# A change to a kernel

A Trainium2 kernel in Tile. Each change is traced through the code before it is run; then its result is given, and at the end why.

## The inputs

From the reference program:

~~~python
D_MODEL = 1024
BATCH = 1
SEQ = 1024
DEPTH = 1
HEAD_DIM = 64
NA_HEADS = 8
NA_WIDTH = NA_HEADS * HEAD_DIM
NA_KH = 8
NA_KW = 16
GRID_W = 64
SWA_Q_HEADS = 8
SWA_KV_HEADS = 2
SWA_WIDTH = SWA_Q_HEADS * HEAD_DIM
SWA_KV_WIDTH = SWA_KV_HEADS * HEAD_DIM
SWA_WINDOW = 128
SWA_BLOCK = 128
ROPE_THETA = 10000.0
MIX_WIDTH = NA_WIDTH + SWA_WIDTH
LN_EPS = 1e-5
MASK_VALUE = -1e30
SECTION_WIDTHS = (NA_WIDTH, NA_WIDTH, NA_WIDTH, NA_WIDTH, SWA_WIDTH, SWA_KV_WIDTH, SWA_KV_WIDTH, SWA_WIDTH)
IN_WIDTH = sum(SECTION_WIDTHS)
SPLIT_POINTS = tuple(sum(SECTION_WIDTHS[:i + 1]) for i in range(len(SECTION_WIDTHS) - 1))
DEEPNORM_ALPHA = (2.0 * DEPTH) ** 0.25
DEEPNORM_BETA = (8.0 * DEPTH) ** -0.25
kernel_name = "hymba_natten_swa_deepnorm_encoder"
_drawn_inputs = setup_inputs
def setup_inputs(seed: int = 0) -> dict:
    key = jax.random.key(seed)
    k_x, k_in, k_rpb, k_sink, k_out, k_g, k_b = jax.random.split(key, 7)
    x = jax.random.normal(k_x, (BATCH, SEQ, D_MODEL), jnp.float32)
    col_scale = jnp.concatenate([
        jnp.ones((2 * NA_WIDTH,), jnp.float32),
        jnp.full((NA_WIDTH,), DEEPNORM_BETA, jnp.float32),
        jnp.ones((NA_WIDTH + SWA_WIDTH + SWA_KV_WIDTH,), jnp.float32),
        jnp.full((SWA_KV_WIDTH,), DEEPNORM_BETA, jnp.float32),
        jnp.ones((SWA_WIDTH,), jnp.float32),
    ])
    w_in = jax.random.normal(k_in, (DEPTH, D_MODEL, IN_WIDTH), jnp.float32) * (D_MODEL ** -0.5) * col_scale
    rel_pos_bias = 0.02 * jax.random.normal(k_rpb, (DEPTH, NA_HEADS, 2 * NA_KH - 1, 2 * NA_KW - 1), jnp.float32)
    sink_logits = 0.5 * jax.random.normal(k_sink, (DEPTH, SWA_Q_HEADS), jnp.float32)
    w_out = jax.random.normal(k_out, (DEPTH, MIX_WIDTH, D_MODEL), jnp.float32) * (MIX_WIDTH ** -0.5) * DEEPNORM_BETA
    ln_gain = 1.0 + 0.02 * jax.random.normal(k_g, (DEPTH, D_MODEL), jnp.float32)
    ln_bias = 0.02 * jax.random.normal(k_b, (DEPTH, D_MODEL), jnp.float32)
    return {"x": x, "w_in": w_in, "rel_pos_bias": rel_pos_bias, "sink_logits": sink_logits,
            "w_out": w_out, "ln_gain": ln_gain, "ln_bias": ln_bias}
def setup_inputs(seed=0):
    import zlib
    import numpy as np
    out = dict(_drawn_inputs(seed))
    spreads = {}
    factors = {'rel_pos_bias': 64.0, 'sink_logits': 64.0, 'ln_gain': 7.316, 'ln_bias': 7.415}
    for name, (base, spread) in spreads.items():
        noise = np.random.default_rng([zlib.crc32(name.encode()), seed]).standard_normal(out[name].shape)
        drawn = base * np.exp(spread * noise) if base else spread * noise
        out[name] = __import__('jax').numpy.asarray(drawn.astype(out[name].dtype))
    for name, factor in factors.items():
        out[name] = (out[name] * factor).astype(out[name].dtype)
    return out
~~~

## The kernel

This version passes the check below. Parts that the changes do not touch are left out, as marked.

~~~python
from contextlib import ExitStack
import concourse.bass as bass
import concourse.tile as tile
from concourse import mybir
from concourse.masks import make_identity
F32 = mybir.dt.float32
F32R = mybir.dt.float32r
F16 = mybir.dt.float16
I32 = mybir.dt.int32
BF16 = mybir.dt.bfloat16
AF = mybir.ActivationFunctionType
ALU = mybir.AluOpType
S = 1024
D = 1024
HD = 64
GW = 64
ROWS = 16
KT = D // 128
ALPHA = 2.0 ** 0.25
EPS = 1e-5
NEG = -1e30
PSCALE = 2.0 ** 14
MSCALE = 2.0 ** -44
QSCALE = 2.0 ** -15
LTT, LPP, BP, BH, BR, ND, NA, NX, F1 = 1, 6, 2, 9, 5, 1, 1, 6, 0.2
NSPLIT, NP = 6, 2
ORDER = ["zb0", "z0", "zb1", "kb", "qb0", "z1", "qb1", "zb2", "qb2", "k0", "qb3", "zb3", "q0", "k1", "q1",
         "k2", "q2", "z2", "k3", "q3", "z3"]
NPRO = 6
NS = 21 - NPRO
NR = 8
FILL = ORDER[NPRO:]
FILL_AT = [0, 8, 17, 25, 33, 41, 49, 57, 66, 74, 81, 89, 97, 105, 112, 121, 123.5, 126, 128, 131, 136]
ZTAG = {"z3": "zv", "zb3": "zc", "z2": "zs", "zb1": "zd", "zb2": "ze"}
KO = (2, 3, 4, 5, 6, 7, 0, 1)
X1_AT = ((0,), (1,), (2,), (3, 4), (5,), (6, 7), (), ())
Z3_END = 119
WIN_AT = [186, 202, 218, 234]
VA_AT = [46, 49, 52, 55]
VA_STEP = [(0, 1, 1), (0, 1, 3), (1, 0, 1), (1, 0, 3)]
WO_TAG = ("wor", "wor", "raw", "raw") + ("wr",) * 5 + ("wor", "wor", "raw", "raw", "raw", "wr", "wr")
WO_SCAN = ((9, 2), (12, 4), (10, 6), (13, 8), (14, 10), (15, 13))
WO_PREV = {15: ("s", 9), 0: ("s", 10), 1: ("s", 15), 2: ("s", 12), 3: ("s", 13), 11: ("s", 14)}
WO_SCALE = 55
M_AT = [105, 112, 118, 120]
WO_AT = [67, 71, 75, 79, 84, 88, 93, 98]
WO_LD = [16, 22, 19, 25, 36, 39, 42, 45, 48, 112, 116, 28, 130, 130, 130, 130]
WP = 256
WIN0 = (0, 8, 24, 40)
WINW = (24, 32, 32, 24)
NROW = (11, 12)
NKEY = tuple(12 * w for w in WINW)
BOFF = (0, 23 * WINW[0], 23 * WINW[0], 23 * (WINW[0] + WINW[1]))
BTOT = 23 * (WINW[0] + WINW[1] + WINW[3])
ROPE_PERM = list(range(0, 16)) + list(range(32, 48)) + list(range(16, 32)) + list(range(48, 64))
SWAP = list(range(16, 32)) + list(range(0, 16))
def hybrid_block(ctx, tc, xT, x, wt, wv, wo, bias, sink, gain, lbias, cos, sin, bmask, out):
    nc = tc.nc
    PS = bass.MemoryType.PSUM
    const = ctx.enter_context(tc.tile_pool(name="const", bufs=1))
    big = ctx.enter_context(tc.tile_pool(name="big", bufs=8))
    wp = ctx.enter_context(tc.tile_pool(name="wp", bufs=3))
    zp = ctx.enter_context(tc.tile_pool(name="zp", bufs=1))
    dram = ctx.enter_context(tc.tile_pool(name="dram", bufs=1, space=bass.MemoryType.DRAM))
    ps2 = ctx.enter_context(tc.tile_pool(name="ps2", bufs=2, space=PS))
    ps1 = ctx.enter_context(tc.tile_pool(name="ps1", bufs=1, space=PS))
    def bank(tag):
        bufs = {"pj": 2, "s": 4, "t": 2}[tag]
        return (ps1 if bufs == 1 else ps2).tile([128, 512], F32, tag=tag, name=f"ps_{tag}", bufs=bufs)
    vd = dram.tile([4, S, 256], F16, name="vd")
    vwin = [dram.tile([4, ROWS, WINW[b] * 256], F16, name=f"vwin{b}") for b in range(4)]
    taken = [0]
    def big_tile(name, shape=(128, 2, 512), dt=F32R):
        n = taken[0]
        taken[0] += 1
        tag = "big" if n < 8 or 16 <= n < 24 or n >= 32 + NS else "big2"
        return big.tile(list(shape), dt, tag=tag, name=name)
    xh, xl, x16h, x16l = {}, {}, {}, {}
    for half in range(2):
        for k in range(KT):
            t = big_tile(f"x{half}{k}", dt=F32 if half else F32R)
            xh[half, k], xl[half, k] = t[:, 0, :], t[:, 1, :]
    zt = {}
    def zslot(name, tag="z"):
        return zp.tile([128, S], F32, tag=tag, name=name, bufs=3 if tag == "z" else 1)
    identf = const.tile([128, 128], F32, name="identf")
    make_identity(nc, identf)
    vb = zp.tile([128, 8, 2, 2, HD], F16, tag="zv", name="vb", bufs=1)
    vsc = const.tile([128, 1], F32, name="vsc")
    vrs = const.tile([128, 1], F32, name="vrs")
    zc = const.tile([128, 3], F32, name="zc")
    zi = const.tile([128, 2], F32, name="zi")
    mc = const.tile([128, 1], F32, name="mc")
    wom = const.tile([128, 16], F32, name="wom")
    wog = const.tile([128, 1], F32, name="wog")
    wos = const.tile([128, 1], F32, name="wos")
    yc = const.tile([128, 1], F32, name="yc")
    invt = const.tile([128, 2], F32, name="invt")
    NT = len(ORDER)
    unit = const.tile([128, 2], F32, name="unit")
    runit = const.tile([128, 2], F32, name="runit")
    xrs, xsc, wvs = unit[:, 0:1], runit[:, 0:1], runit[:, 1:2]
    vdq = const.tile([128, 1], F32, name="vdq")
    NW = NPRO + 1
    wm = const.tile([128, 2 * NPRO + NS], F32, name="wm")
    wg = const.tile([128, NW], F32, name="wg")
    wsc = const.tile([128, NW], F32, name="wsc")
    inv = const.tile([128, NW], F32, name="inv")
    sg = const.tile([128, 3], F32, name="sg")
    rsg = const.tile([128, 1], F32, name="rsg")
    junk = zp.tile([128, 2048], BF16, tag="ze", name="junk", bufs=1)
    warm = const.tile([128, 128], F16, name="warm")
    nc.vector.memset(warm, 0.0)
    ones = const.tile([128, 128], BF16, name="ones")
    nc.vector.memset(ones, 2.0 ** -13)
    bm = const.tile([128, 384], F32, name="bm")
    sk = const.tile([128, 8], F32, name="sk")
    nsk = const.tile([128, 8], F32, name="nsk")
    raws, parts, tiles = {}, {}, {}
    def stk(kind):
        if kind == "q":
            return tiles["kq"].tile([128, S], F16, tag="qs", name="qs", bufs=4)
        return tiles["kq"].tile([128, S], F16, tag="ks", name="ks", bufs=8)
    ENG = ("act", "dve", "pool", "sp")
    queues = {e: [] for e in ENG}
    clock = {"step": None}
    class Op:
        def __init__(self, eng, fn, deps, prio):
            self.eng, self.fn, self.deps, self.step = eng, fn, [d for d in deps if d is not None], None
            self.prio, self.born, self.lag = prio, clock["step"], 2 if eng == "sp" else 0
        def emit(self):
            self.fn()
            self.step = -1 if clock["step"] is None else clock["step"]
    def enq(eng, fn, *deps, prio=1, after=0):
        op = Op(eng, fn, deps, prio)
        if clock["step"] is not None:
            queues[eng].append(op)
        elif after:
            events.setdefault(ran[0] + after, []).append(op.emit)
        else:
            op.emit()
        return op
    ran, events = [0], {}
    def pop(eng, n, top=1, same=False):
        q = queues[eng]
        ready = [op for op in q if op.prio <= top and all(
            d.step is not None and d.step + d.lag < clock["step"] + (same and op.prio == 0 and d.eng == "act") for d in op.deps)]
        for op in sorted(ready, key=lambda op: op.prio)[:n]:
            q.remove(op)
            op.emit()
    def need(*ops):
        for op in ops:
            if op.step is None:
                need(*op.deps)
                queues[op.eng].remove(op)
                op.emit()
    NH = 2 * len(ORDER)
    NL = NH - 2 * NR
    def w_load(m):
        if m < NL:
            raw = wp.tile([128, 4, 128], F32, tag="wr", name=f"wr{m}", bufs=5)
            nc.sync.dma_start(raw, wt[m // 2, m % 2])
            raws[m] = raw
    def w_split(m):
        if m >= NH:
            return
        def hi():
            h = wp.tile([128, 4, 128], F16, tag="wh", name=f"wh{m}", bufs=4)
            l = wp.tile([128, 4, 128], F16, tag="wl", name=f"wl{m}", bufs=4)
            parts[m] = (h, l)
            nc.scalar.activation(h, raws[m], AF.Copy, scale=scale)
        def lo():
            h, l = parts[m]
            raw = raws.pop(m)
            nc.gpsimd.tensor_scalar(raw, raw, scale, 1.0, op0=ALU.mult, op1=ALU.mult)
            nc.gpsimd.tensor_sub(l, raw, h)
        g = min(m // 2, NPRO)
        scale = wsc[:, g:g + 1]
# ... lines 179 to 184 left out
    def w_scan(m):
        nc.scalar.activation(junk[:, :512], raws[m].rearrange("p k c -> p (k c)"), AF.Abs, accum_out=wm[:, m:m + 1])
# ... lines 187 to 189 left out
        ps = bank("t")
# ... lines 191 to 212 left out
    def own(kind, p, j):
        if (kind, p, j) not in stks:
            stks[kind, p, j] = stk(kind)
        return stks[kind, p, j]
    def split_hl(h, l, src, scaled, eng):
        def hi():
            if scaled:
                nc.scalar.activation(h(), src, AF.Copy, scale=QSCALE)
            else:
                nc.scalar.copy(h(), src)
        def lo():
            if scaled:
                nc.vector.scalar_tensor_tensor(l(), src, QSCALE, h(), op0=ALU.mult, op1=ALU.subtract)
            else:
                (nc.gpsimd if eng == "pool" else nc.vector).tensor_sub(l(), src, h())
        return hi, lo
    def split_q(p, half, src, dep=None):
        sl = slice(512 * half, 512 * half + 512)
        ops = []
# ... lines 232 to 240 left out
        return ops
    def split_k(p, half, src, dep=None):
        sl = slice(512 * half, 512 * half + 512)
        ops = []
# ... lines 245 to 250 left out
            def dup_(w, j=j, a=a, o=o):
                t = own(w, p, j)
                nc.gpsimd.tensor_copy(t[o, sl], t[a, sl])
# ... lines 254 to 260 left out
    def rope(ps, half):
        live = clock["step"] is not None
        sl = slice(512 * half, 512 * half + 512)
        eng, mul = ("pool", nc.gpsimd) if live else ("dve", nc.vector)
        raw = tiles["ap"].tile([128, 512], F32, tag="va", name="rp_raw", bufs=6)
        sw = tiles["ap"].tile([128, 512], F32, tag="va", name="rp_sw", bufs=6)
        o1 = enq("act", lambda: nc.scalar.activation(raw, ps, AF.Copy, scale=QSCALE), prio=0)
        o2 = enq("dve", lambda: nc.vector.stream_shuffle(sw, raw, SWAP), o1, after=2)
        o3 = enq(eng, lambda: mul.tensor_mul(raw, raw, tiles["cos"][:, sl]), o2, after=3)
        o4 = enq(eng, lambda: mul.tensor_mul(sw, sw, tiles["sin"][:, sl]), o2, after=3)
        o5 = enq(eng, lambda: mul.tensor_add(raw, raw, sw), o3, o4, after=4)
        return raw, o1, o5
# ... lines 273 to 300 left out
    def z_col(e):
        i = 0 if e in (4, 0, 5) else 1 if e == 1 else 2
        return zc[:, i:i + 1]
    groups = []
    def new_group():
        if len(groups) >= 2:
            need(*groups[-2])
        return bank("pj")
# ... lines 309 to 336 left out
    def run_to(c):
        while ran[0] < c:
            pump(1)
            ran[0] += 1
            for fn in events.pop(ran[0], ()):
                fn()
    def pump(n):
        while n > 0 and fill:
            try:
                next(fill[0])
                n -= 1
            except StopIteration:
                fill.pop(0)
    ordered = ExitStack()
    with ExitStack() as vctx:
        vp = vctx.enter_context(tc.tile_pool(name="vp", bufs=2))
        vw = vctx.enter_context(tc.tile_pool(name="vw", bufs=1))
        wvh, wvl = [], []
        wvm = vw.tile([128, KT], F32, name="wvm")
        ps = bank("t")
        for _ in range(26):
            nc.tensor.matmul(ps[:, :128], warm, warm, start=True, stop=True)
        wraw, xraw, nst = {}, {}, [0]
        def wv_stage(k):
            nst[0] += 1
            return vp.tile([128, 640], F32, tag=("wvr", "vt")[(nst[0] - 1) // 3 % 2], name="wvraw", bufs=3)
        def load_x(half, k, cuts=(0, 512)):
            raw = xraw[k] = vp.tile([128, 512], F32, tag="xr", name="xraw", bufs=4)
            for a, b in zip(cuts, cuts[1:]):
                nc.sync.dma_start(raw[:, a:b], xT[half, k, :, a:b])
                yield
            for a, b in zip(cuts, cuts[1:]):
                (nc.scalar.copy if len(cuts) == 2 else nc.vector.tensor_copy)(xh[half, k][:, a:b], raw[:, a:b])
                yield
            for a, b in zip(cuts, cuts[1:]):
                nc.vector.tensor_sub(xl[half, k][:, a:b], raw[:, a:b], xh[half, k][:, a:b].bitcast(F32))
                yield
        def load_wv(k, cuts=(0, 640)):
            raw = wraw[k] = wv_stage(k)
            for a, b in zip(cuts, cuts[1:]):
                nc.sync.dma_start(raw[:, a:b], wv[k, :, a:b])
                yield
            h = vw.tile([128, 640], F32R, name=f"wvh{k}")
            l = vw.tile([128, 640], F32R, name=f"wvl{k}")
            wvh.append(h)
            wvl.append(l)
            for a, b in zip(cuts, cuts[1:]):
                nc.scalar.copy(h[:, a:b], raw[:, a:b])
                yield
            for a, b in zip(cuts, cuts[1:]):
                (nc.gpsimd if k >= 6 else nc.vector).tensor_sub(l[:, a:b], raw[:, a:b], h[:, a:b].bitcast(F32))
                yield
        def first_tiles():
            xr = vp.tile([128, 512], F32, tag="xr", name="xraw", bufs=4)
            wr = wv_stage(0)
            h = vw.tile([128, 640], F32R, name="wvh0")
            l = vw.tile([128, 640], F32R, name="wvl0")
            wvh.append(h)
            wvl.append(l)
            for a in (0, 256):
                if a == 0:
                    nc.sync.dma_start(wr[:, :320], wv[0, :, :320])
                nc.sync.dma_start(xr[:, a:a + 256], xT[0, 0, :, a:a + 256])
            nc.sync.dma_start(wr[:, 320:], wv[0, :, 320:])
            xa, xb = xh[0, 0], xl[0, 0]
            for a in range(2):
                xs, ws = slice(256 * a, 256 * a + 256), slice(320 * a, 320 * a + 320)
                nc.scalar.copy(h[:, ws], wr[:, ws])
                nc.vector.tensor_copy(xa[:, xs], xr[:, xs])
                nc.vector.tensor_sub(xb[:, xs], xr[:, xs], xa[:, xs].bitcast(F32))
                nc.vector.tensor_sub(l[:, ws], wr[:, ws], h[:, ws].bitcast(F32))
        def wv_sum(k):
            nc.scalar.activation(junk[:, :640], wvh[k].bitcast(F32), AF.Abs, accum_out=wvm[:, k:k + 1])
        def interleave(*gens):
            gens = list(gens)
            while gens:
                gens = [g for g in gens if next(g, g) is not g]
        def v_mms(ps, t, a, k, passes=(0, 1, 2)):
            ts = slice(128 * (t % 4), 128 * (t % 4) + 128)
            cs = slice(320 * a, 320 * a + 320)
            for i in passes:
                if t < 4:
                    lh, rh = ((xh[0, k], wvh[k]), (xl[0, k], wvh[k]), (xh[0, k], wvl[k]))[i]
                else:
                    (xa, xb), (wa, wb) = (x16h[1, k], x16l[1, k]), wv16[k]
                    lh, rh = ((xa, wa), (xb, wa), (xa, wb))[i]
                ko = KO if t >= 4 else range(KT)
                nc.tensor.matmul(ps[:, :320], lh[:, ts], rh[:, cs],
                                 start=(k == ko[0] and i == 0), stop=(k == ko[-1] and i == 2))
        AXX = mybir.AxisListType.X
        xm = const.tile([128, 16], F32, name="xm")
        def x_max(half, k):
            i = 8 * half + k
            nc.vector.tensor_reduce(xm[:, i:i + 1], xh[half, k] if half else xh[half, k].bitcast(F32), axis=AXX, op=ALU.max,
                                    apply_absolute_value=True)
        def x1_load(k):
            nc.sync.dma_start(xh[1, k], xT[1, k])
        least = vw.tile([32, 2], F32, name="least")
        nc.gpsimd.memset(least[:, 0:1], 2.0 ** -16)
        nc.gpsimd.memset(least[:, 1:2], 2.0 ** -30)
        def scales():
            g2 = vw.tile([128, 2], F32, name="g2")
            ta, tb = (vw.tile([128, 2, 32], F32, name=f"t{n}") for n in "ab")
            m4 = vw.tile([32, 2, 4], F32, name="m4")
# ... lines 441 to 452 left out
        wq = [zslot(f"wq{i}") for i in range(3)] + [zslot("wq3", "zc"), zslot("wq4", "zs"), zslot("wq5", "zd")]
        wq = [t.bitcast(F16)[:, 640 * i:640 * i + 640] for t in wq for i in range(3)]
        wv16 = [(wq[2 * k], wq[2 * k + 1]) for k in range(KT)]
        def wv_again(k):
            wraw[k] = wv_stage(k)
            nc.sync.dma_start(wraw[k], wv[k])
        def wv_hi(k):
            nc.scalar.activation(wv16[k][0], wraw[k], AF.Copy, scale=wvs)
        def wv_lo(k):
            h, l = wv16[k]
            nc.vector.scalar_tensor_tensor(l, wraw.pop(k), wvs, h, op0=ALU.mult, op1=ALU.subtract)
            if k in (2, 3):
                wv_again(k - 2)
        def x0_again(k):
            xraw[k] = vp.tile([128, 512], F32, tag="xr", name="xraw2", bufs=4)
            nc.sync.dma_start(xraw[k], xT[0, k])
        def x16_part(half, k):
            raw = xh[1, k] if half else xraw.pop(k)
            if (half, k) not in x16h:
                for j in (k // 2,) if half else (2, 3, 0, 1):
                    t = big_tile(f"xf{half}{2 * j}", (128, 2, 2, 512), F16)
                    for i in range(2):
                        x16h[half, 2 * j + i], x16l[half, 2 * j + i] = t[:, i, 0, :], t[:, i, 1, :]
            h, l = x16h[half, k], x16l[half, k]
            nc.scalar.activation(h, raw, AF.Copy, scale=xsc)
            nc.vector.scalar_tensor_tensor(l, raw, xsc, h, op0=ALU.mult, op1=ALU.subtract)
            if not half and k >= 4:
                x0_again(k - 4)
        v32 = [vw.tile([128, 640], F32, name=f"v32_{t}") for t in range(8)]
        vm = vw.tile([128, 8], F32, name="vm")
        def v_out(ps, t, a, eng="act"):
            cs = slice(320 * a, 320 * a + 320)
            if t >= 4:
                nc.scalar.activation(v32[t][:, cs], ps[:, :320], AF.Copy, scale=vdq)
            else:
                (nc.scalar.copy if eng == "act" else nc.vector.tensor_copy)(v32[t][:, cs], ps[:, :320])
        def v_max(t):
            nc.vector.tensor_reduce(vm[:, t:t + 1], v32[t], axis=AXX, op=ALU.max, apply_absolute_value=True)
        tags = ("pj", "pj", "s", "s", "t", "t", "s", "s")
        banks = [bank(t) for t in tags]
        ordered.enter_context(tc.manual_schedule())
        first_tiles()
        interleave(load_x(0, 1), load_wv(1))
        for k in range(KT):
            if k + 2 < KT:
                gens = load_x(0, k + 2), load_wv(k + 2)
                for i in range(2):
                    for g in gens:
                        next(g)
            for j in X1_AT[k]:
                x1_load(j)
            wv_sum(k)
# ... lines 505 to 510 left out
            for a in range(2):
                for ts in ((0, 1), (2, 3)) if k == 0 else ((0, 1, 2, 3),) if k < KT - 1 else ((0,), (1,), (3,), (2,)):
                    for ps in (0,), (1,), (2,):
                        for t in ts:
                            v_mms(banks[2 * t + a], t, a, k, ps)
        x_max(0, 7)
        x_max(1, 6)
        x_max(1, 7)
        scales()
        for m in range(5):
            w_load(m)
        nc.sync.dma_start(bm, bmask)
        nc.sync.dma_start(sk, sink)
        def ahead(i):
            if i < KT:
                k = KO[i]
                wv_hi(k)
                x16_part(1, k)
                wv_lo(k)
        wv_hi(KO[0])
        x16_part(1, KO[0])
        for i, eng in ((0, "act"), (2, "act"), (6, "dve"), (1, "dve"), (3, "act"), (7, "act")):
            v_out(banks[i], i // 2, i % 2, eng)
        wv_lo(KO[0])
        ahead(1)
        v_out(banks[4], 2, 0)
        ahead(2)
        v_out(banks[5], 2, 1)
        nc.vector.tensor_mul(vdq, unit[:, 0:1], unit[:, 1:2])
        part = {i: bank(tags[i]) for i in (0, 1, 2, 3, 6, 7)}
        for i, k in enumerate(KO):
            ahead(i + 3)
            if 1 <= i < 5:
                w_scan(i - 1)
            if i >= 3:
                x16_part(0, (i + 1) % KT)
            for ps in ((0,), (1,), (2,)) if i < 2 else ((0, 1, 2),):
                for a in range(2):
                    for t in (0, 1, 3):
                        v_mms(part[2 * t + a], 4 + t, a, k, ps)
            if i in (4, 6):
                w_scale(i // 2 - 2)
# ... lines 553 to 555 left out
        def sum_load(i):
            if i < NS:
                sums[i] = big_tile(f"ws{i}", (128, 2, 4, 128), F32)
                nc.sync.dma_start(sums[i], wt[NPRO + i].rearrange("h p k c -> p h k c"))
        for i in range(4):
            sum_load(i)
        for t in (0, 1, 3):
            for a in range(2):
                v_out(part[2 * t + a], 4 + t, a)
        nc.vector.tensor_scalar_mul(nsk, sk, -1.0)
        for a in range(2):
            ps = bank(tags[4 + a])
            for k in KO:
                v_mms(ps, 6, a, k)
# ... lines 570 to 580 left out
        v_max(6)
        def table_load(nm, src, tag):
            tiles[nm] = zslot(nm, tag)
            nc.sync.dma_start(tiles[nm], src)
        vg = vw.tile([128, 1], F32, name="vg")
        def v_scale():
            nc.vector.tensor_reduce(vg, vm, axis=AXX, op=ALU.max)
            ps = bank("s")
            nc.tensor.transpose(ps[:, :128], vg.to_broadcast([128, 128]), identf)
            nc.vector.tensor_reduce(vg, ps[:, :128], axis=AXX, op=ALU.max)
            nc.vector.tensor_scalar_max(vg, vg, 2.0 ** -100)
            nc.vector.tensor_scalar(vg.bitcast(I32), vg.bitcast(I32), 0x7F800000, None, op0=ALU.bitwise_and)
            nc.vector.tensor_scalar_mul(vsc, vg, 2.0 ** -14)
            nc.vector.reciprocal(vrs, vsc)
            nc.vector.tensor_scalar_mul(vsc, vsc, 1.0 / PSCALE)
        vts = {}
        def v_part(t):
            if t > 0:
                vt, v3 = vts.pop(t - 1)
                nc.vector.scalar_tensor_tensor(vt[:, :, 1, :], v3, vrs, vt[:, :, 0, :], op0=ALU.mult, op1=ALU.subtract)
                nc.vector.tensor_copy(vb[:, t - 1], vt[:, 8:10])
                nc.sync.dma_start(
                    vd[:, 128 * (t - 1):128 * t, :].rearrange("q p e -> p q e"),
                    vt[:, 0:8].rearrange("p (q h) i e -> p q (h i e)", h=2))
            if t < 8:
                vt = vp.tile([128, 10, 2, HD], F16, tag=("vt", "wvr")[t % 2], name=f"vt{t}", bufs=3)
                v3 = v32[t].rearrange("p (h e) -> p h e", e=HD)
                nc.scalar.activation(vt[:, :, 0, :], v3, AF.Copy, scale=vrs)
                vts[t] = vt, v3
        def sum_w(i):
            t, c = sums[i].rearrange("p h k c -> p (h k c)"), 2 * NPRO + i
            if i >= NS - NR:
                for h in range(2):
                    raws[2 * (NPRO + i) + h] = sums[i][:, h]
            if i not in (1, 4, 7):
                nc.scalar.activation(junk[:, :1024], t, AF.Abs, accum_out=wm[:, c:c + 1])
            else:
                nc.vector.tensor_reduce(wm[:, c:c + 1], t, axis=AXX, op=ALU.add, apply_absolute_value=True)
            sum_load(i + 4)
        def at(c, fn, *a):
            events.setdefault(c, []).append(lambda: fn(*a))
        at(16, v_scale)
        at(20, table_load, "cos", cos, "zc")
# ... lines 624 to 628 left out
        at(219, w_scale, NPRO)
        fill.extend(project(n) for n in ORDER[:NPRO])
        run_to(100)
    rawp = ctx.enter_context(tc.tile_pool(name="rawp", bufs=3, reuse_waits="tile"))
    actx = ExitStack()
    tiles["kq"] = actx.enter_context(tc.tile_pool(name="kq", bufs=4, reuse_waits="tile"))
    ap = actx.enter_context(tc.tile_pool(name="ap", bufs=3, reuse_waits="tile"))
    tiles["ap"] = ap
    va = {}
    def window(b):
        bulk["last"] = bulk["step"]
        nc.sync.dma_start(vwin[b], vd.rearrange("q (r c) e -> q r (c e)", c=GW)[
            :, :, 256 * WIN0[b]:256 * (WIN0[b] + WINW[b])])
    def gather_v(p, b):
        w = WINW[b]
        t = ap.tile([128, 4, 256], F16, tag="va", name=f"va{p}_{b}", bufs=6)
        bulk["last"] = bulk["step"]
        nc.sync.dma_start(t[:4 * w], vwin[b][p].rearrange("(g i) (c e) -> (i c) g e", g=4, e=256))
        va[p, b] = t
    def unit_list():
        us = []
        for p in range(4):
            for j in range(2):
                for i in range(8):
                    us.append(("b", p, j, i, i % 2 == 1))
        for p in range(4):
            for j in range(2):
                for b in range(4):
                    for half in range(2):
                        us.append(("a", p, j, (b, half), half == 1))
        return us
    units = unit_list()
    split = [ap.tile([128, 3, 2, 128], F16, name=f"split{i}", bufs=1) for i in range(NSPLIT)]
    sns = [ap.tile([128, 388], F32, name=f"sn{i}", bufs=1) for i in range(2)]
    for t in split:
        nc.gpsimd.memset(t, 0.0)
    LD = 7
    bulk = {"last": None, "step": None}
    st = {}
    on = {}
    def geom(u):
        g, p, j, t, _ = u
        if g == "a":
            b, half = t
            w = WINW[b]
            return NKEY[b], [4 * w] * 3
        lo, hi = max(t - 1, 0), min(t + 2, 8)
        return 128 * (hi - lo), [128] * (hi - lo)
    def stage_load(u, i):
        g, p, j, t, _ = u
        n, _c = geom(u)
        if g == "a":
            b, half = t
            if half == 0 and b != 2:
                bulk["last"] = clock["step"] + 1
                bt = ap.tile([128, 23 * WINW[1]], F32, tag="bs", name="bias", bufs=BR)
                o, m = BOFF[b], 23 * WINW[b]
                nc.sync.dma_start(bt[:, :m], bias[2 * p + j, :, o:o + m])
                bv = bt[:, :m]
                ld = Op("sp", None, [], 1)
                ld.step = i
                op = enq("pool", lambda: nc.gpsimd.tensor_scalar(bv, bv, rsg, -1.0, op0=ALU.mult, op1=ALU.mult),
                         ld, prio=0)
                st["bias"] = bt, op
            o = 11 * WINW[b] * half
            st[u, "b"] = st["bias"][0][:, o:o + NROW[half] * WINW[b]], st["bias"][1]
    def stage_qk(u):
        g, p, j, t, _ = u
        n, _c = geom(u)
        ps = bank("s")
        m, end = n, 384
        if g == "a":
            b, half = t
            m, end = NROW[half] * WINW[b], 384 if half else 384 - WINW[1]
            q = stks["q", p, j][:, 512 * half + 128 * b:512 * half + 128 * b + 128]
            sl = [stks[w, p, j].rearrange("p (r c) -> p r c", c=GW)[
                :, 4 * half:4 * half + NROW[half], WIN0[b]:WIN0[b] + WINW[b]] for w in ("kh", "kl")]
            bias_t, op = st.pop((u, "b"))
            need(op)
            init = 3e38
        else:
            q = stks["q", f"b{p}", j][:, 128 * t:128 * t + 128]
            lo = max(t - 1, 0) * 128
            kv = p // 2
            sl = [stks[w, "b", kv][:, lo:lo + n] for w in ("kh", "kl")]
            bias_t = bm[:, 128 if t == 0 else 0:(128 if t == 0 else 0) + n]
            h = 2 * p + j
            init = nsk[:, h:h + 1]
        nc.tensor.matmul(ps[:, :m], q, sl[0], start=True, stop=False)
        nc.tensor.matmul(ps[:, :m], q, sl[1], start=False, stop=True)
        s0 = sns[units.index(u) % 2]
        sn = s0[:, end - m:]
        if g == "b" and t < 2:
            nc.vector.tensor_copy(s0[:, 384:385], nsk[:, h:h + 1])
        elif units.index(u) == 64:
            nc.vector.memset(s0[:, 384 - WINW[1]:384], -NEG)
        nm = ap.tile([128, 1], F32, tag="nm", name="nm", bufs=6)
        c = min(p, 1) if g == "b" else 2
        nc.vector.tensor_tensor_reduce(sn[:, :m], ps[:, :m], bias_t, sg[:, c:c + 1], init,
                                       op0=ALU.add, op1=ALU.min, accum_out=nm)
        st[u, "sn"] = sn
        st[u, "ps"] = ps
        st[u, "nm"] = nm
    def stage_exp(u):
        n, _c = geom(u)
        m = n + 1 if u[0] == "b" else n
        sn, nm = st.pop((u, "sn")), st.pop((u, "nm"))
        pt = st.pop((u, "ps"))
        k = units.index(u) % 4
        if k == 0:
            st["sm"] = ap.tile([128, 4], F32, tag="sm", name="sm", bufs=4)
        sm = st["sm"]
        st[units.index(u) // 4, "sm"] = sm
        nc.scalar.activation(pt[:, :m], sn[:, :m], AF.Exp, bias=nm, scale=-1.0, accum_out=sm[:, k:k + 1])
        st[u, "p"] = pt
    def stage_tr(u):
        g, p, j, t, _ = u
        n, ch = geom(u)
        pt = st.pop((u, "p"))
        c, m = ch[0], len(ch)
        hl = split[units.index(u) % NSPLIT]
        src = pt[:, :n].rearrange("p (k c) -> p k c", c=c)
        nc.scalar.activation(hl[:, :m, 0, :c], src, AF.Copy, scale=PSCALE)
        nc.vector.scalar_tensor_tensor(hl[:, :m, 1, :c], src, PSCALE, hl[:, :m, 0, :c],
                                       op0=ALU.mult, op1=ALU.subtract)
        tr = ap.tile([128, 6, 128], F16, tag="tr", name="tr", bufs=BH)
        nc.sync.dma_start(tr[:, :2 * m, :], hl[:, :m].rearrange("p k i c -> p (k i c)"), transpose=True)
        st[u, "tr"] = tr
    def quad(q):
        g, p, j, t, _ = units[4 * q]
        return g, p, j, t // 4 if g == "b" else t[0] // 2
    def stage_pv(q):
        ps = st[q, "o"] = bank("t")
        for m in range(4):
            u = units[4 * q + m]
            g, p, j, t, _ = u
            n, ch = geom(u)
            tr = st.pop((u, "tr"))
            c = ch[0]
            mms = []
            for i in range(len(ch)):
                if g == "a":
                    b, half = t
                    v = [va[p, b][:c, i + half, 128 * j + 64 * e:128 * j + 64 * e + 64] for e in range(2)]
                else:
                    v = [vb[:, max(t - 1, 0) + i, p // 2, e, :] for e in range(2)]
                ph, pl = tr[:c, 2 * i, :], tr[:c, 2 * i + 1, :]
                mms += [(ph, v[0]), (ph, v[1]), (pl, v[0])]
            for i, (a, b_) in enumerate(mms):
                nc.tensor.matmul(ps[:, HD * m:HD * m + HD], a, b_, start=(i == 0), stop=(i == len(mms) - 1))
    def stage_on(q):
        g, p, j, h = quad(q)
        ps = st.pop((q, "o"))
        ri = ap.tile([128, 4], F32, tag="ri", name="ri", bufs=4)
        nc.vector.reciprocal(ri, st.pop((q, "sm")))
        if j == 0:
            on[g, p, h] = ap.tile([128, 4, 2, HD], F32, tag="on", name="on", bufs=2)
        nc.vector.tensor_mul(on[g, p, h][:, :, j, :], ps[:, :4 * HD].rearrange("p (m e) -> p m e", e=HD),
                             ri.unsqueeze(2).to_broadcast([128, 4, HD]))
    def stage_ot(q):
        g, p, j, h = quad(q)
        if j == 0:
            return
        need(*stk_ops.get(f"zb{p}" if g == "b" else f"z{p}", ()))
        ps = bank("t")
        o = on.pop((g, p, h))
        for i in range(4):
            nc.tensor.transpose(ps[:, 128 * i:128 * i + 128], o[:, i].rearrange("p h e -> p (h e)"), identf)
        if g == "b":
            z = zt[4 + p][:, 512 * h:512 * h + 512]
            nc.vector.scalar_tensor_tensor(z, ps, z_col(4 + p), z, op0=ALU.mult, op1=ALU.mult)
        else:
            for i in range(2):
                b = 2 * h + i
                z = zt[p].rearrange("p (r c) -> p r c", c=GW)[:, :, 16 * b:16 * b + 16]
                src = ps[:, 256 * i:256 * i + 256].rearrange("p (r c) -> p r c", c=16)
                nc.vector.scalar_tensor_tensor(z, src, z_col(p), z, op0=ALU.mult, op1=ALU.mult)
    for b in range(4):
        at(WIN_AT[b], window, b)
    run_to(48 * NPRO)
    fill.extend(project(n) for n in FILL)
    FILL_N = [48] * len(FILL) + [9, 9, 6, 12, 24]
    pumped = [0]
    def pump_to(u):
        n = 0
        for k, c in enumerate(FILL_N):
            u0, u1 = FILL_AT[k], FILL_AT[k + 1]
            n += int(c * min(max((u - u0) / (u1 - u0), 0), 1))
        pump(n - pumped[0])
        pumped[0] = max(n, pumped[0])
    mh, ml = {}, {}
    EO = (4, 5, 6, 7, 0, 1, 2, 3)
    def m_alloc(e):
        if e >= 4:
            t = big_tile(f"m{e}", (128, 2, S), F16)
        else:
            t = tiles["fp"].tile([128, 2, S], F16, tag="m", name=f"m{e}", bufs=4)
        mh[e], ml[e] = t[:, 0, :], t[:, 1, :]
    def m_split(e, sl, hi, lo):
        hi(mh[e][:, sl], zt[e][:, sl])
        lo(ml[e][:, sl], zt[e][:, sl], mh[e][:, sl])
    WO_SEQ = [(e, a) for a in range(2) for e in EO[:4]] + [(e, a) for e in EO[4:] for a in range(2)]
    wo_parts = {}
    wo_raw = {}
    def wo_load(n, scan=False):
        tag = ("wor" if n in (9, 10, 15) else "raw") if scan else WO_TAG[n]
        pool, bufs = (rawp, 3) if tag == "raw" else (wp, {"wr": 5, "wor": 2}[tag])
        raw = pool.tile([128, 512], F32, tag=tag, name=f"wor{n}", bufs=bufs)
        e, a = WO_SEQ[n]
        nc.sync.dma_start(raw, wo[e, :, 512 * a:512 * a + 512])
        wo_raw[("s", n) if scan else n] = raw
    wo_ops = {}
    def wo_scan(n, scan=False):
        def act():
            raw = wo_raw.pop(("s", n))
            nc.scalar.activation(raw, raw, AF.Abs, accum_out=wom[:, n:n + 1])
        def dve():
            nc.vector.tensor_reduce(wom[:, n:n + 1], wo_raw[n], axis=mybir.AxisListType.X, op=ALU.add,
                                    apply_absolute_value=True)
        load = load_ops["wo", ("s", n) if scan else n]
        wo_ops["s", n] = enq("act", act, load) if scan else enq("dve", dve, load)
    def wo_scale():
        need(*[wo_ops["s", n] for n in range(16)])
        ps = bank("t")
        nc.tensor.matmul(ps[:, :16], ones, wom.bitcast(BF16)[:, 1::2], start=True, stop=True)
        nc.vector.tensor_reduce(wog, ps[:, :16], axis=mybir.AxisListType.X, op=ALU.max)
        nc.vector.tensor_scalar_max(wog, wog, 2.0 ** -30)
        nc.vector.tensor_scalar(wog.bitcast(I32), wog.bitcast(I32), 0x7F800000, None, op0=ALU.bitwise_and)
        nc.vector.tensor_scalar(wos.bitcast(I32), wog.bitcast(I32), 0x7F800000, None, op0=ALU.bitwise_xor)
        nc.vector.tensor_scalar(yc, wog, mc, 1.0, op0=ALU.mult, op1=ALU.mult)
    def wo_split(n):
        def hi():
            if n % 2 == 0:
                if n < 8:
                    t = big_tile(f"wo{n}", (128, 2, 2, 512), F16)
                else:
                    t = tiles["fp"].tile([128, 2, 2, 512], F16, tag="wo", name=f"wo{n}", bufs=4)
                for i in range(2):
                    wo_parts[n + i] = [t[:, i, 0, :], t[:, i, 1, :]]
            if hi_eng == "act":
                nc.scalar.activation(wo_parts[n][0], wo_raw[n], AF.Copy, scale=wos)
            else:
                nc.vector.tensor_scalar_mul(wo_parts[n][0], wo_raw[n], wos)
        def lo():
            h, l = wo_parts[n]
            raw = wo_raw.pop(n)
            if q == "dve":
                nc.vector.scalar_tensor_tensor(l, raw, wos, h, op0=ALU.mult, op1=ALU.subtract)
            else:
                nc.gpsimd.tensor_scalar(raw, raw, wos, 1.0, op0=ALU.mult, op1=ALU.mult)
                nc.gpsimd.tensor_sub(l, raw, h)
# ... lines 880 to 885 left out
    def m_queue(e):
        m_alloc(e)
        m_ops[e] = []
        for h in (slice(0, 512), slice(512, S)):
            o = enq("act", lambda h=h: nc.scalar.copy(mh[e][:, h], zt[e][:, h]))
            m_ops[e].append(enq("pool", lambda h=h: nc.gpsimd.tensor_sub(
                ml[e][:, h], zt[e][:, h], mh[e][:, h]), o))
    LT, LP = LTT, LPP
    LO = LP + 4
    Q30 = LP + 3 + 4 * (len(units) // 4 - 2)
    NU = len(units)
    def out_mms(t, a, ps, es, c=(0, 512)):
        o, w = c
        ts, cs = slice(128 * t, 128 * t + 128), slice(o, o + w)
        ps = ps[:, o:o + w]
# ... lines 901 to 910 left out
    def out_head(ts, es, tag):
        for t in ts:
            if tag == "pj":
                obank[t, 0] = new_group()
                groups.append([])
            elif tag is not None:
                obank[t, 0] = bank(tag)
        for e in es:
            for t in ts:
                yield from out_mms(t, 0, obank[t, 0], [e])
    def final():
        actx.close()
        fp = ctx.enter_context(tc.tile_pool(name="fp", bufs=2, reuse_waits="tile"))
        eps = fp.tile([128, 1], F32, name="eps", bufs=1)
# ... lines 925 to 937 left out
        def x_load(t):
            if t < 8:
                xrs[t] = fp.tile([128, D], F32, tag="xr", name="xr", bufs=NX)
                nc.sync.dma_start(xrs[t], x[t])
                nc.scalar.activation(xrs[t], xrs[t], AF.Copy, scale=ALPHA)
        def residual(t, a, ps, c=(0, 512)):
            if a == 0:
                stats[t] = fp.tile([128, 8, 6], F32, tag="stats", name="stats")
            o, w = c
            xv = xrs[t][:, 512 * a + o:512 * a + o + w]
            nc.vector.scalar_tensor_tensor(xv, ps[:, o:o + w], yc, xv, op0=ALU.mult, op1=ALU.add)
            b = 128 if t == 7 else 512
            for i in range(w // b):
                nc.vector.bn_stats(stats[t][:, (512 * a + o) // b + i, :], xv[:, b * i:b * i + b])
        def row_stats(t):
            mv = fp.tile([128, 2], F32, tag="mv", name="mv")
            nc.vector.bn_aggr(mv, stats[t][:, :8 if t == 7 else 2, :])
            sd = fp.tile([128, 1], F32, tag="sd", name="sd")
            nc.scalar.activation(sd, mv[:, 1:2], AF.Sqrt, bias=eps)
            return mv, sd
        def row_scale(mv, sd):
            rstd = fp.tile([128, 1], F32, tag="rstd", name="rstd")
            nc.vector.reciprocal(rstd, sd)
            nmr = fp.tile([128, 1], F32, tag="nmr", name="nmr")
            nc.vector.scalar_tensor_tensor(nmr, mv[:, 0:1], -1.0, rstd, op0=ALU.mult, op1=ALU.mult)
            return rstd, nmr
        HP, H0, H1 = slice(0, WP), slice(WP, WP + 256), slice(WP + 256, 1024)
        def norm_ahead(t):
            nc.gpsimd.tensor_mul(xrs[t][:, HP], xrs[t][:, HP], gb[:, HP])
        def norm_last(t):
# ... lines 968 to 973 left out
            dr, dn = (fp.tile([128, 128], F32, name=n, bufs=1) for n in ("dr", "dn"))
# ... lines 975 to 984 left out
        def norm(t):
# ... lines 986 to 995 left out
            nc.gpsimd.tensor_add(xr[:, h1], xr[:, h1], bb[:, h1])
            nc.sync.dma_start(out[ts, h1], xr[:, h1])
        for t in range(NX):
            x_load(t)
        def finish(t, a, ps):
            residual(t, a, ps)
            halves.setdefault(t, set()).add(a)
            for n in range(normed[0], t + 1):
                if n < 7 and len(halves.get(n, ())) == 2:
                    norm(n)
                    x_load(n + NX)
                    normed[0] += 1
        halves, normed = {}, [0]
        for t, tag in ((0, "t"), (1, "t"), (2, "s")):
            obank[t, 1] = bank(tag)
            list(out_mms(t, 1, obank[t, 1], EO[:4]))
        for e in EO[4:]:
            for t, a in sorted(obank):
                list(out_mms(t, a, obank[t, a], [e]))
                if e == EO[-1]:
                    finish(t, a, obank[t, a])
        tags = iter(("pj", "t", "pj", "t", "s", "s", "s", "s"))
        for t, a in ((3, 1), (4, 1), (5, 0), (5, 1), (6, 0), (6, 1)):
            ps = bank(next(tags))
            list(out_mms(t, a, ps, EO))
            finish(t, a, ps)
        ps = bank(next(tags))
        list(out_mms(7, 0, ps, EO))
        residual(7, 0, ps)
        pn = bank("t")
        norm_ahead(7)
        for c, tag in (((0, 256), "s"), ((256, 128), "pj"), ((384, 128), "pj")):
            ps = bank(tag)
            list(out_mms(7, 1, ps, EO, c))
            residual(7, 1, ps, c)
        with tc.manual_schedule():
            norm_last(7)
    fill.extend((out_head((0,), EO[:3], "pj"), out_head((1,), EO[:3], "pj"),
                 out_head((0, 1), EO[3:4], None), out_head((2,), EO[:4], "s"),
                 out_head((3, 4), EO[:4], "s")))
    gain_tile = []
    def gain_load():
        gain_tile.append(zslot("gb"))
        nc.sync.dma_start(gain_tile[0], gain.partition_broadcast(128))
    clock["step"] = 0
    for i in range(-LD, NU + LO):
        if 0 <= i + LD < NU:
            stage_load(units[i + LD], i)
        if i < 0:
            continue
# ... lines 1046 to 1048 left out
        if i in VA_AT:
            gather_v(0, VA_AT.index(i))
        for n, at_ in WO_SCAN:
            if at_ == i:
                load_ops["wo", ("s", n)] = enq("sp", lambda n=n: wo_load(n, True), wo_ops.get(WO_PREV.get(n) if n == 15 else None))
                wo_scan(n, True)
        for n in range(16):
            if WO_LD[n] == i:
# ... lines 1057 to 1061 left out
        if i == WO_SCALE:
            wo_scale()
        for n in range(len(WO_AT)):
            if WO_AT[n] == i:
                wo_split(n)
        if i == 131:
            enq("sp", gain_load, *m_ops[4])
        if i in M_AT:
            m_queue(4 + M_AT.index(i))
        if bulk["last"] != i or (queues["sp"] and i - queues["sp"][0].born > 2):
            pop("sp", 1 if i < 118 else 3)
        if i < NU:
            u = units[i]
            if u[3] in (0, 4):
                need(*stk_ops[f"b{u[1]}", u[2], u[3] // 4])
            if u[3] == (0, 0):
                need(*stk_ops[u[1], u[2], 0], *stk_ops[u[1], u[2], 1])
            stage_qk(u)
        q, m = divmod(i - LP - 3, 4)
        if i >= Q30 + 2:
            q, m = (NU // 4 - 2, i - Q30 - 2) if i < Q30 + 4 else divmod(i - LP - 3, 4)
        elif i >= Q30:
            q, m = -1, 0
        if m == 0 and 0 <= q - 1 < NU // 4:
            stage_ot(q - 1)
        if m == 0 and 0 <= q < NU // 4:
            stage_pv(q)
        if i > Z3_END:
            pop("dve", 1, 0)
        if 0 <= i - LT < NU:
            stage_tr(units[i - LT])
        pop("act", 1, 0)
        pump_to(i + F1)
        if 0 <= q < NU // 4:
            g, p, j, h = quad(q)
            if g == "a" and p < 3 and (j, h, m) in VA_STEP:
                gather_v(p + 1, VA_STEP.index((j, h, m)))
        if m == 1 and 0 <= q < NU // 4:
            stage_on(q)
        pop("dve", ND if i < M_AT[1] else 2, same=True)
        if i < NU:
            stage_exp(units[i])
        pop("act", NA if i < M_AT[0] and len(queues["act"]) < 5 else 2)
        pop("pool", NP)
        pump_to(i + 1)
    pump(10 ** 6)
# ... lines 1108 to 1111 left out
def _host(inputs):
# ... lines 1113 to 1135 left out
    for half in range(2):
        for b in (0, 1, 3):
            r, c = rr + 8 * half, cc + 16 * b
            kr = np.repeat(np.arange(NROW[half]) + 4 * half, WINW[b])
            kc = np.tile(np.arange(WINW[b]) + WIN0[b], NROW[half])
# ... lines 1141 to 1154 left out
    sg = np.tile(np.repeat([-1.0, 1.0], 16), 2)
    arr["cos"] = np.tile(c[f], (2, 1)).astype(np.float32)
    arr["sin"] = np.tile(s[f] * sg[:, None], (2, 1)).astype(np.float32)
    d = np.arange(384)[None, :] - 128 - np.arange(128)[:, None]
    arr["bmask"] = np.where(np.abs(d) <= 128, 0.0, NEG).astype(np.float32)
    return arr
_NAMES = ["xT", "x", "wt", "wv", "wo", "bias", "sink", "gain", "lbias", "cos", "sin", "bmask"]
def kernel(**inputs):
# ... lines 1163 to 1167 left out
    for name in _NAMES:
        a = host[name]
        arrays[f"in_{name}"] = a
        args.append(nc.dram_tensor(f"in_{name}", a.shape, mybir.dt.from_np(a.dtype), kind="ExternalInput").ap())
    o = nc.dram_tensor("out_0", (1024, 1024), F32, kind="ExternalOutput").ap()
    with tile.TileContext(nc, schedule_with_timeline_sim=True) as tc, ExitStack() as ctx:
        hybrid_block(ctx, tc, *args, o)
    r = run_bass_kernel_spmd(nc, [arrays], core_ids=[0])
    return r.results[0]["out_0"].reshape(1, 1024, 1024)
~~~

## The check

Each version is built for the chip and then run in the instruction-level simulator with its race detector on. The run must end, and the outputs must be finite and agree with the reference within bounds. A version can fail by a data race, a semaphore race, a deadlock, NaN or inf, wrong values, a read of memory that it has not written, or a refusal by the build. The simulator fills memory that was never written with NaN and refuses most reads of bytes that still belong to an earlier tile. Tile gives a tile its slot at its first write; tiles of one tag take their slots in the order in which the code first writes them, while other ready work may be reordered; a deadlock over slots is found when the kernel is built.

## Change 1, to the kernel above

~~~diff
--- before.py
+++ after.py
@@ -22,8 +22,8 @@
 PSCALE = 2.0 ** 14
 MSCALE = 2.0 ** -44
 QSCALE = 2.0 ** -15
-LTT, LPP, BP, BH, BR, ND, NA, NX, F1 = 1, 6, 2, 9, 5, 1, 1, 6, 0.2
-NSPLIT, NP = 6, 2
+LTT, LPP, BP, BH, BR, ND, NA, NX, F1 = 1, 6, 2, 4, 5, 1, 1, 6, 0.2
+NSPLIT, NP = 3, 2
 ORDER = ["zb0", "z0", "zb1", "kb", "qb0", "z1", "qb1", "zb2", "qb2", "k0", "qb3", "zb3", "q0", "k1", "q1",
          "k2", "q2", "z2", "k3", "q3", "z3"]
 NPRO = 6
@@ -63,10 +63,16 @@
     zp = ctx.enter_context(tc.tile_pool(name="zp", bufs=1))
     dram = ctx.enter_context(tc.tile_pool(name="dram", bufs=1, space=bass.MemoryType.DRAM))
     ps2 = ctx.enter_context(tc.tile_pool(name="ps2", bufs=2, space=PS))
-    ps1 = ctx.enter_context(tc.tile_pool(name="ps1", bufs=1, space=PS))
+    halves_s = []
+    def pair_bank():
+        return ps2.tile([128, 2, 512], F32, tag="s", name="ps_s", bufs=2)
     def bank(tag):
-        bufs = {"pj": 2, "s": 4, "t": 2}[tag]
-        return (ps1 if bufs == 1 else ps2).tile([128, 512], F32, tag=tag, name=f"ps_{tag}", bufs=bufs)
+        if tag == "s":
+            if not halves_s:
+                t = pair_bank()
+                halves_s.extend((t[:, 0, :], t[:, 1, :]))
+            return halves_s.pop(0)
+        return ps2.tile([128, 512], F32, tag=tag, name=f"ps_{tag}", bufs=2)
     vd = dram.tile([4, S, 256], F16, name="vd")
     vwin = [dram.tile([4, ROWS, WINW[b] * 256], F16, name=f"vwin{b}") for b in range(4)]
     taken = [0]
@@ -489,7 +495,7 @@
         def v_max(t):
             nc.vector.tensor_reduce(vm[:, t:t + 1], v32[t], axis=AXX, op=ALU.max, apply_absolute_value=True)
         tags = ("pj", "pj", "s", "s", "t", "t", "s", "s")
-        banks = [bank(t) for t in tags]
+        banks = {i: bank(tags[i]) for i in (0, 1, 2, 6, 3, 7, 4, 5)}
         ordered.enter_context(tc.manual_schedule())
         first_tiles()
         interleave(load_x(0, 1), load_wv(1))
@@ -537,7 +543,7 @@
         ahead(2)
         v_out(banks[5], 2, 1)
         nc.vector.tensor_mul(vdq, unit[:, 0:1], unit[:, 1:2])
-        part = {i: bank(tags[i]) for i in (0, 1, 2, 3, 6, 7)}
+        part = {i: bank(tags[i]) for i in (0, 1, 2, 6, 3, 7)}
         for i, k in enumerate(KO):
             ahead(i + 3)
             if 1 <= i < 5:
@@ -658,7 +664,7 @@
                         us.append(("a", p, j, (b, half), half == 1))
         return us
     units = unit_list()
-    split = [ap.tile([128, 3, 2, 128], F16, name=f"split{i}", bufs=1) for i in range(NSPLIT)]
+    split = [ap.tile([128, 6, 2, 128], F16, name=f"split{i}", bufs=1) for i in range(NSPLIT)]
     sns = [ap.tile([128, 388], F32, name=f"sn{i}", bufs=1) for i in range(2)]
     for t in split:
         nc.gpsimd.memset(t, 0.0)
@@ -695,7 +701,10 @@
     def stage_qk(u):
         g, p, j, t, _ = u
         n, _c = geom(u)
-        ps = bank("s")
+        if units.index(u) % 2 == 0:
+            halves_s.clear()
+            st["pair"] = pair_bank()
+        ps = st["pair"][:, units.index(u) % 2, :]
         m, end = n, 384
         if g == "a":
             b, half = t
@@ -728,6 +737,7 @@
                                        op0=ALU.add, op1=ALU.min, accum_out=nm)
         st[u, "sn"] = sn
         st[u, "ps"] = ps
+        st[units.index(u) // 2, "pair"] = st["pair"]
         st[u, "nm"] = nm
     def stage_exp(u):
         n, _c = geom(u)
@@ -740,20 +750,33 @@
         sm = st["sm"]
         st[units.index(u) // 4, "sm"] = sm
         nc.scalar.activation(pt[:, :m], sn[:, :m], AF.Exp, bias=nm, scale=-1.0, accum_out=sm[:, k:k + 1])
-        st[u, "p"] = pt
-    def stage_tr(u):
-        g, p, j, t, _ = u
-        n, ch = geom(u)
-        pt = st.pop((u, "p"))
-        c, m = ch[0], len(ch)
-        hl = split[units.index(u) % NSPLIT]
-        src = pt[:, :n].rearrange("p (k c) -> p k c", c=c)
-        nc.scalar.activation(hl[:, :m, 0, :c], src, AF.Copy, scale=PSCALE)
-        nc.vector.scalar_tensor_tensor(hl[:, :m, 1, :c], src, PSCALE, hl[:, :m, 0, :c],
-                                       op0=ALU.mult, op1=ALU.subtract)
-        tr = ap.tile([128, 6, 128], F16, tag="tr", name="tr", bufs=BH)
-        nc.sync.dma_start(tr[:, :2 * m, :], hl[:, :m].rearrange("p k i c -> p (k i c)"), transpose=True)
-        st[u, "tr"] = tr
+    def stage_tr(k):
+        pt = st.pop((k, "pair"))
+        two = [units[2 * k], units[2 * k + 1]]
+        hl = split[k % NSPLIT]
+        tr = ap.tile([128, 12, 128], F16, tag="tr", name="tr", bufs=BH)
+        sizes = [geom(u) for u in two]
+        if sizes[0] == sizes[1]:
+            n, ch = sizes[0]
+            c, m = ch[0], len(ch)
+            parts_ = [(pt[:, :, :n].rearrange("p u (k c) -> p u k c", c=c),
+                       hl.rearrange("p (u k) i c -> p u k i c", u=2)[:, :, :, :, :c], slice(None))]
+            at_ = (0, 3)
+        else:
+            at_ = (0, 3) if sizes[0][0] > sizes[1][0] else (3, 0)
+            parts_ = []
+            for j in range(2):
+                n, ch = sizes[j]
+                o, m = at_[j], len(ch)
+                parts_.append((pt[:, j, :n].rearrange("p (k c) -> p k c", c=128), hl[:, o:o + m], None))
+        for src, dst, f in parts_:
+            h, l = (dst[:, :, :, 0, :], dst[:, :, :, 1, :]) if f is not None else (dst[:, :, 0, :], dst[:, :, 1, :])
+            nc.scalar.activation(h, src, AF.Copy, scale=PSCALE)
+            nc.vector.scalar_tensor_tensor(l, src, PSCALE, h, op0=ALU.mult, op1=ALU.subtract)
+        w = 2 * (len(sizes[0][1]) + len(sizes[1][1]))
+        nc.sync.dma_start(tr[:, :w, :], hl.rearrange("p k i c -> p (k i c)")[:, :128 * w], transpose=True)
+        for j in range(2):
+            st[two[j], "tr"] = tr[:, 2 * at_[j]:]
     def quad(q):
         g, p, j, t, _ = units[4 * q]
         return g, p, j, t // 4 if g == "b" else t[0] // 2
@@ -1088,8 +1111,8 @@
             stage_pv(q)
         if i > Z3_END:
             pop("dve", 1, 0)
-        if 0 <= i - LT < NU:
-            stage_tr(units[i - LT])
+        if 0 <= i - LT < NU and (i - LT) % 2 == 1:
+            stage_tr((i - LT) // 2)
         pop("act", 1, 0)
         pump_to(i + F1)
         if 0 <= q < NU // 4:
~~~

### Trace

1. Hunks in order.
- Constants: BH 9→4 (`tr` slots), NSPLIT 6→3.
- `bank("s")` returns halves of `pair_bank()`, a [128,2,512] F32 PSUM tile, tag "s", bufs 2. Pool `ps1` is gone.
- `banks` becomes a dict allocated in the order 0,1,2,6,3,7,4,5. `part` uses 0,1,2,6,3,7.
- `split` tiles grow to [128,6,2,128].
- `stage_qk` takes a pair at even units and indexes its half. `st[k,"pair"]` is stored.
- `stage_tr(k)` handles two units, with one `tr` tile [128,12,128] and one transpose DMA.
- The loop calls `stage_tr` only when (i-LT) is odd.

2. PSUM capacity. Tag pj has 2 banks and t has 2. Tag s has 2 slots of 2×512×4 = 4096 bytes, which is 4 banks. The sum is 8 of 8. A half is exactly 2 KiB, so each half is one bank, and a matmul into `ps[:, :m]` with m ≤ 384 stays in one bank.

3. SBUF. `tr` was 9×6×128×2 = 13824 bytes and is now 4×12×128×2 = 12288. `split` was 6×1536 = 9216 and is now 3×3072 = 9216. Space falls.

4. V phase. Are the halves grouped so that an early reuse does not need a bank that is read late?
- Tag s gives banks 2,6 to pair A and 3,7 to pair B. First writes at k=0 are a=0: banks 0,2,4,6, then a=1: 1,3,5,7. A precedes B, as allocated.
- The six `v_out` calls before `part` run in the order 0,2,6,1,3,7, so A and B are both drained in program order before `part` is written.
- In `part`, the first trip writes 0,2,6, then 1,3,7: again A, then B. Each of the eight accumulation groups owns a bank, so no `start=True` clears the bits of another group. Closed.

5. `v_scale` at event 16 calls `bank("s")`. Four halves were popped for `banks` and four for `part`, so `halves_s` is empty. A third-generation pair takes A's old slot, after `v_out` of part 2 and 6. One half remains in the list. Could it later alias a live unit? `stage_qk` for unit 0 executes `halves_s.clear()` and takes a fresh pair, so the stale half is dropped. It was never written or read.

6. Main loop, pair lifetime, LT=1. Pair k is taken at i=2k. `stage_exp` of its halves runs at i=2k and 2k+1. `stage_tr(k)` runs when i-1 = 2k+1, so at i=2k+2.
- First trips: i=0 pair 0; i=2 pair 1, then tr(0); i=4 pair 2 takes pair 0's slot. The readers of pair 0 were issued at i=2. No circular wait.
- Middle: i=64 writes pair 32, and pair 30 was read at i=62.
- Last: pair 63 at i=126, unit 127 at i=127, tr(63) at i=128. The condition `i - LT < NU` gives 127 < 128, so it runs.
At even i, `stage_qk` comes before tr(k-1) in the body, but it needs only pair k-2.

7. Does one half's use collide with the other's? The PE writes half 1 while ScalarE or VectorE uses half 0, and those are different banks. The PSUM page of the Trainium skill says pairs of engines on different banks run clean. Same-bank pairs (matmul, reduce, exp, copy, subtract) go through one tile and are ordered by its tracked accesses.

8. Shapes in `stage_tr`. Does the equal branch address correctly?
- "a" units: pair (b,0),(b,1) has equal geometry. For b=0, n=288, c=96, three chunks. src is [128,2,3,96]; dst `[:, :, :, 0, :]` is [128,2,3,96] with steps 768,256,1. That is three free dims, and u,k merge because 768 = 3×256.
- For b=1, n=384 and c=128: the same form.
- The copy and the subtract each read both banks in one instruction. The advanced page says trn2 may read several PSUM banks in one instruction. The subtract has one PSUM tensor input and one SBUF tensor input, which is legal.
- "b" pairs (2,3) and (4,5): 384 and 384, equal branch.

9. Unequal branch. Pair (0,1): n=256 and 384, `at_ = (3, 0)`. Unit 1 fills chunks 0..2 and unit 0 fills 3..4. w = 2×5 = 10 blocks, which is chunks 0..4 exactly. Pair (6,7): 384 and 256, `at_ = (0, 3)`, the same cover. If the short unit came first there would be a hole; the swap prevents it.

10. Readback. Block number is 2·chunk+i, since `hl` flattens as (k i c). `tr[:, 2*at_[j]:]` starts at block 0 or 6, and `stage_pv` reads `tr[:c, 2*i, :]` and `2*i+1`. For the short unit, i runs to 1, so blocks 6..9, inside the ten written. For a full unit at offset 3, blocks 6..11 with w=12. All written.

11. Unwritten source bytes. At c=96, columns 96..127 of each block are not written by the copy, yet the DMA reads them. The `memset` over every `split` tile covers the enlarged shape, and later contents are finite. `stage_pv` takes only `[:c]` rows of `tr`.

12. `tr` slots, BH=4. `stage_pv(q)` runs at i=4q+9 and takes pairs 2q and 2q+1. tr(2q+3) is issued at i=4q+8, so pairs 2q..2q+3 are live: four. tr(2q+4) is at i=4q+10, after pv(q). The tail is the suspicious part: Q30 = 9+120 = 129, and pv(30) is delayed to i=131. The last DMA, tr(63) at i=128, takes pair 59's slot, freed by pv(29) at i=125. Pairs 60..63 fill four slots and no fifth is requested. pv(31) is at i=133. No deadlock.

13. `split` reuse. Pair k+3 overwrites pair k's buffer. The writes wait for the earlier transpose's completion, and that DMA's own waits concern earlier program entries. One SP stream still carries all transposes, so no second crossbar stream appears. The longer transpose has 2-byte elements, 128 partitions and whole 128-column blocks. The Trainium skill does not state a size limit that 1536 columns would cross.

14. Tail `bank("s")`. FILL_AT puts the first "s" `out_head` at 128..131, and at i=127 `pump_to(128)` gives it zero steps. It therefore starts after unit 127 has taken its half and after tr(63) at i=128.
- Pair 64 = (2,0),(3,0). Pair 65 = (4,0),(2,1) and needs pair 63's readers, issued at i=128.
- In `final`, pair 66 = (6,0),(6,1) needs (2,0) and (3,0) finished, which the EO[4:] loop does. Pair 67 = (7,0) and the first slice of (7,1); it needs (4,0) and (2,1), finished in the same loop. The second use of pair 67 requests no slot, so no wait closes on itself.

15. Names. `st[k,"pair"]` has a key distinct from "sm", "o" and "tr", and the second unit stores the same tile again. `ps1` appears in no printed line after its removal. `project`, `w_scale`, `out_mms` and `norm_last` are partly left out and no verdict is placed on them; the printed fragment of one uses `bank("t")`.

16. Weighing. Every slot count closes exactly, and no unordered access or misplaced block was found. The riskiest new access is the paired PSUM read plus the 12-block transpose into four `tr` slots. It closes on `stage_pv(q)` at i=4q+9 coming before tr(2q+4) at i=4q+10, and on the `at_` swap. The remaining doubt is a builder limit on the longer transpose or on the 4-D operands. The forecast is a pass.

Verdict before the run: it passes the check (chance of passing: 86 in 100).

### Result

The version passed the check. It also gave the right result on a Trainium2 chip.

## Why change 1 passed

A near version deadlocked:

~~~text
DeadlockException: Deadlock detected!
Tile ps_s_1515 (needed by I-1516, InstMatmult from kernel.py::725) is waiting for a slot of tag 's' of pool 'ps2' (bufs=2); all of that tag's slots are held by ps_s_1486, ps_s_898.
If the tiles on a line above must be live at the same time, raise bufs= for their tag or give some of them another tag.
  line 1195, in kernel: with tile.TileContext(nc, schedule_with_timeline_sim=True) as tc, ExitStack() as ctx:
~~~

From that version to this one:

~~~diff
--- before.py
+++ after.py
@@ -703,4 +703,5 @@
         n, _c = geom(u)
         if units.index(u) % 2 == 0:
+            halves_s.clear()
             st["pair"] = pair_bank()
         ps = st["pair"][:, units.index(u) % 2, :]
~~~

The place most easily broken is the half left over from `v_scale`. Before it, `banks` and `part` take four halves each, so `halves_s` is empty. Its `bank("s")` then opens a pair, uses one half and leaves the other listed. In the passing version `halves_s.clear()` at unit 0 discards that half, so the pair is free once `v_scale` has read it, and the score pairs have both slots.

Without the clear, the half stays listed until the tail, because `stage_qk` calls `pair_bank()` directly. The first `out_head` with tag "s" would then pop and write it, so the old pair stays live through the whole score loop. The message fits: `ps_s_1515` waits while `ps_s_1486` and `ps_s_898` hold both slots. Likely `ps_s_898` is the `v_scale` pair, and the other two are score pairs 0 and 1.

One remaining slot is too few: pair k+1 is first written at i=2k+2 by `stage_qk`, and `stage_tr(k)`, the last reader of pair k, comes later in that same trip. The end of the `ordered` manual schedule is not printed, so the exact cycle is likely. The deciding rule comes from code and message: a tile keeps its slot until its last access, even if only one half is used late.

The trace in hindsight. The forecast was right. Steps 5 and 6 decided it: the clear drops the spare half, and pair k needs only the slot of pair k-2. Step 5 asked whether the half could "alias a live unit"; it did not see that, without the clear, the half would hold a whole slot until the tail.

Step 4 is false in "The six `v_out` calls before `part`": there are eight, since banks 4 and 5 are also drained there. The A-then-B order stands.

The counts in steps 3, 12 and 14 recompute correctly. The pass and the chip result settle step 16's doubts about the 12-block transpose and the operands with several free dimensions. Step 15 left `project` and others unjudged.

To carry over. When single-bank tiles are merged into pairs handed out by halves, check at each switch of allocator whether a spare half stays listed, since its late use holds the whole pair's slot until then.
